# Two hybrid decoder layers: SSM, block attention, memory attention, gated feed-forward

A Trainium2 kernel in raw Bass, and a series of changes to it. Each change is traced through the code, then its result is given.

The kernel runs one instruction stream per engine inside a block, and only semaphores order the engines. SP loads weight units into four slots; ACT makes a rounded high part and DVE the remainder, and the tensor engine forms each weight product in three passes. In the SSD loop, pass j transposes tile j of `xbc` in `bank` 2, builds decay rows in banks 4 and 5, and two passes later multiplies into bank 3 or 6. `ssd_cb` uses bank 2 once per group of four tiles, and `ssd_ssq` sums a group's squares in bank 7 for the normalisation factor that ACT makes. `m_part` then accumulates the output projection in banks 4 to 7.

## The inputs

The reference program's inputs, by name, type and shape:

~~~text
x: float32 [1, 256, 1024]
mem: float32 [1, 256, 1024]
mix_pre_g: float32 [2, 1024]
mix_post_g: float32 [2, 1024]
ssm_w_in: float32 [1, 1024, 5152]
ssm_conv_w: float32 [1, 4, 3072]
ssm_conv_b: float32 [1, 3072]
ssm_dt_bias: float32 [1, 32]
ssm_a_log: float32 [1, 32]
ssm_d: float32 [1, 32]
ssm_norm_g: float32 [1, 2048]
ssm_w_out: float32 [1, 2048, 1024]
kv_norm_g: float32 [1024]
w_kv: float32 [1024, 2048]
moba_w_q: float32 [1, 1024, 1024]
moba_w_o: float32 [1, 1024, 1024]
rel_bias: float32 [32, 16]
mem_norm_g: float32 [1024]
mem_pre_g: float32 [2, 1024]
mem_post_g: float32 [2, 1024]
mem_w_q: float32 [2, 1024, 1024]
mem_w_kv: float32 [2, 1024, 2048]
mem_w_o: float32 [2, 1024, 1024]
ffn_pre_g: float32 [2, 1024]
ffn_post_g: float32 [2, 1024]
ffn_w_gu: float32 [2, 1024, 5632]
ffn_w_down: float32 [2, 2816, 1024]
~~~

## The kernel

This version passes the check below. Parts that the changes do not touch are left out, as marked.

~~~python
import math
from contextlib import ExitStack
import concourse.bass as bass
from concourse import mybir
F32, F32R, BF16 = mybir.dt.float32, mybir.dt.float32r, mybir.dt.bfloat16
ALU = mybir.AluOpType
ACT = mybir.ActivationFunctionType
AX = mybir.AxisListType
P = 128
D = 1024
S = 256
ST = S // P
KD = D // P
EPS = 1e-6
DI = 2 * D
SSM_HEADS, SSM_GROUPS, NSTATE, HD = 32, 4, 128, 64
XT = DI // P
CONV = DI + 2 * SSM_GROUPS * NSTATE
CT = CONV // P
GT = XT // SSM_GROUPS
TAPS = 4
DFF = 2816
FT = DFF // P
AH = 16
MH = 4
BUCKETS, MAX_DIST = 32, 128
SLOTS = 4
UNIT = 2048
TC = UNIT // KD
MR = UNIT // D
NEG = -1e30
G_ROW, D_ROW = 32, 64
CAUS = P + S
C_ID, C_TRI, C_CAUS, C_HOT, C_END = 0, P, P + S, 2 * P + S, 2 * P + 2 * S
MOBA_UNITS = [(name, i) for i in range(D // TC) for name in ("mk", "mv")]
KIND = {"xbc": "T", "z": "T", "w_out": "M", "k0": "T", "v0": "V", "q0": "T", "wo0": "M", "gu0": "T", "down0": "M",
        "mq": "T", "mk": "T", "mv": "V", "mo": "M", "k1": "T", "v1": "V", "q1": "T", "wo1": "M", "gu1": "T", "down1": "M"}
PIECES = [
# ... lines 39 to 43 left out
LAG = 2
WARM = [10, 6]
BLAG = 1
CB_STEP = 2
SSD_FILLS = {1: ("k0", 0, 0), 3: ("k0", 0, 1), 4: ("k0", 1, 0), 6: ("k0", 1, 1), 7: ("k0", 2, 0), 9: ("k0", 2, 1),
             10: ("k0", 3, 0), 12: ("k0", 3, 1), 13: ("v0", 0, 0), 15: ("v0", 0, 1), 16: ("v0", 1, 0), 17: ("v0", 1, 1)}
U = {}
NAME_OF = []
# ... lines 52 to 55 left out
NUNITS = len(NAME_OF)
SSD_SPLITS = {}
# ... lines 58 to 60 left out
def freed_by(name, i):
    if name == "params" or name == "xbc":
        return "dve"
    if name in ("gu0", "gu1"):
        return "dve" if i % 2 else "act"
    return "act"
BANKED = [("params", 0)] + [n for n in NAME_OF if KIND[n[0]] != "M"]
V_OF = {n: v for v, n in enumerate(BANKED)}
FREED = []
# ... lines 70 to 74 left out
def reversed_last(ap):
    dims = [list(d) for d in ap.ap]
    step, n = dims[-1]
    dims[-1] = [-step, n]
    return bass.AP(ap.tensor, ap.offset + step * (n - 1), dims)
def program(nc, A, out):
    bias_rows = nc.dram_tensor("bias_rows", [AH, 3 * P], F32).ap()
    def row_tiles(w, k0, k, c0, c):
        return w[k0 * P:(k0 + k) * P, c0:c0 + c].rearrange("(k p) n -> p k n", p=P)
# ... lines 84 to 106 left out
    with ExitStack() as ctx:
        at = [16512]
        def place(name, shape, dtype, offset=None):
            size = math.prod(shape[1:]) * (2 if dtype == BF16 else 4)
            where = at[0] if offset is None else offset
            if offset is None:
                at[0] += -(-size // 32) * 32
            return nc.alloc_sbuf_tensor_at(name, shape, dtype, offset=where)
        def sem(name):
            return ctx.enter_context(nc.semaphore(name))
# ... lines 117 to 140 left out
        PHASE = 49152
# ... lines 142 to 168 left out
        def shared(name, shape, dtype, offset):
            t = place(name, shape, dtype, scratch + offset)
            return t, offset + math.prod(shape[1:]) * (2 if dtype == BF16 else 4)
# ... lines 172 to 195 left out
        bank = ctx.enter_context(nc.psum_tensor("bank", [P, 8, 512], F32))
# ... lines 197 to 240 left out
        class Own:
            def __init__(self, eng, s):
                self.eng, self.sem, self.n = eng, s, 0
            def mark(self, ins):
                ins.then_inc(self.sem, 1)
                self.n += 1
            def wait(self, i=0, per=0):
                self.eng.wait_ge(self.sem, self.n + i * per if per else self.n)
        TURN_GAIN = [A["mix_pre_g"][0], A["mem_norm_g"], A["mem_pre_g"][0], A["ffn_pre_g"][0],
                     A["mix_pre_g"][1], A["kv_norm_g"], A["mem_pre_g"][1], A["ffn_pre_g"][1]]
        POST_GAIN = [A["mix_post_g"][0], A["mem_post_g"][0], A["ffn_post_g"][0],
                     A["mix_post_g"][1], A["mem_post_g"][1], A["ffn_post_g"][1]]
        POST_TURN = [2, 3, 4, 6, 7, None]
        M_OF_POST = ["w_out", "wo0", "down0", "mo", "wo1", "down1"]
        def stat_col(n, t, after):
            return 4 + 4 * n + (2 * t + after if POST_TURN[n] is not None else t)
        def last_unit(name):
            return max(u for (n, _), u in U.items() if n == name)
        def units_ahead(n):
            last = last_unit(M_OF_POST[n])
            return last + (2 if last + 1 < NUNITS and NAME_OF[last + 1][0] == "gu1" else 3)
        def added(k):
            return (GT - 1) * (k // GT) + k % GT
        def every_row(row):
            return bass.AP(row.tensor, row.offset, [[0, P]] + [list(d) for d in row.ap])
        block = ctx.enter_context(nc.Block())
        @block.sync
        def _(sp):
            def load(u):
                name, i = NAME_OF[u]
                if u >= SLOTS:
                    sp.wait_ge(w_used, u - SLOTS + 1)
                src = unit_source(name, i)
                dst = raw[:, u % SLOTS, :].rearrange("p (k n) -> p k n", n=src.shape[-1])
                sp.dma_start(dst, src).then_inc(w_loaded[u % SLOTS], 16)
            for t in range(ST):
                sp.dma_start(x[:, t, :], A["x"][0, t * P:(t + 1) * P, :]).then_inc(x_loaded[t], 16)
            sp.dma_start(pre_row[:], every_row(TURN_GAIN[0])).then_inc(pre_first, 16)
            sp.dma_start(const[:, 0:P], A["consts"][:, 0:P]).then_inc(ident_loaded, 16)
            load(0)
            sp.wait_ge(par_cleared, 1)
            sp.dma_start(par_rows[0:TAPS * CT, 0, :], A["ssm_conv_w"][0].rearrange("k (c p) -> (k c) p", p=P)).then_inc(par_loaded, 16)
            sp.dma_start(par_rows[0:CT, 1, :], A["ssm_conv_b"][0].rearrange("(c p) -> c p", p=P)).then_inc(par_loaded, 16)
            sp.dma_start(par_rows[G_ROW:G_ROW + XT, 1, :], A["ssm_norm_g"][0].rearrange("(c p) -> c p", p=P)).then_inc(par_loaded, 16)
            sp.dma_start(d_pair[D_ROW:D_ROW + XT, :], A["ssm_d"][0].rearrange("(c e) -> c e", e=2)).then_inc(par_loaded, 16)
            load(1)
            sp.dma_start(const[:, P:C_HOT], A["consts"][:, P:C_HOT]).then_inc(const_loaded, 16)
# ... lines 288 to 338 left out
        def _(pe):
            ident = const[:, C_ID:C_ID + P]
            tri_ones = const[:, C_TRI:C_TRI + S]
            def product(dst, passes, first, last):
                for n, (a, b) in enumerate(passes):
                    ins = pe.matmul(dst, a, b, start=first and n == 0, stop=last and n == len(passes) - 1,
                                    skip_group_check=True)
                return ins
            def t_unit(slot, b, act_hi, act_lo, halves=range(2)):
                for c in halves:
                    for k in range(KD):
                        cols = slice(k * TC + c * P, k * TC + (c + 1) * P)
                        wh, wl = hi[:, slot, cols], lo[:, slot, cols]
                        ins = product(bank[:, b, c * S:(c + 1) * S],
                                      [(wh, act_hi[:, k, :]), (wh, act_lo[:, k, :]), (wl, act_hi[:, k, :])],
                                      k == 0, k == KD - 1)
                return ins
            def v_unit(slot, b, act_hi, act_lo, halves=range(2)):
                for t in halves:
                    for k in range(KD):
                        cols = slice(k * TC, (k + 1) * TC)
                        ah, al = act_hi[:, k, t * P:(t + 1) * P], act_lo[:, k, t * P:(t + 1) * P]
                        ins = product(bank[:, b, t * TC:(t + 1) * TC],
                                      [(ah, hi[:, slot, cols]), (ah, lo[:, slot, cols]), (al, hi[:, slot, cols])],
                                      k == 0, k == KD - 1)
                return ins
            def banked(name, i, act_hi, act_lo, free=None):
                u, v = U[(name, i)], V_OF[(name, i)]
                e, n = free or FREED[v - 2]
                pe.wait_ge(t_out[e], n)
                pe.wait_ge(w_lo_done, u + 1)
                f = t_unit if KIND[name] == "T" else v_unit
                f(u % SLOTS, v % 2, act_hi, act_lo).then_inc(w_used, 1)
            def fill(name, *units):
                for i in units:
                    banked(name, i, memT_hi, memT_lo)
            def fill_half(name, i, half):
                u, v = U[(name, i)], V_OF[(name, i)]
                if half == 0:
                    e, n = FREED[v - 2]
                    pe.wait_ge(t_out[e], n)
                    pe.wait_ge(w_lo_done, u + 1)
                f = t_unit if KIND[name] == "T" else v_unit
                ins = f(u % SLOTS, v % 2, memT_hi, memT_lo, [half])
                if half:
                    ins.then_inc(w_used, 1)
            def loop_t(name, iters, free_of_slot):
                u0, v0 = U[(name, 0)], V_OF[(name, 0)]
                for e, n in FREED[v0 - 2:v0]:
                    pe.wait_ge(t_out[e], n)
                with pe.Fori(0, iters) as i:
                    for j in range(5):
                        if j:
                            e, n = free_of_slot(j, i)
                            pe.wait_ge(t_out[e], n)
                        if j < 4:
                            pe.wait_ge(w_lo_done, i * 4 + (u0 + j + 1))
                            t_unit((u0 + j) % SLOTS, (v0 + j) % 2, actT_hi, actT_lo).then_inc(w_used, 1)
            def m_part(name, act_hi, act_lo, ready):
                n = last_unit(name) - U[(name, 0)] + 1
                steps = [(i, t) for i in range(n - 2) for t in range(ST)] + [(i, t) for t in range(ST) for i in (n - 2, n - 1)]
                for i, t in steps:
                    u = U[(name, i)]
                    if t == 0:
                        ready(i)
                        pe.wait_ge(w_lo_done, u + 1)
                    for r in range(MR):
                        k = i * MR + r
                        ah, al = act_hi[:, k, t * P:(t + 1) * P], act_lo[:, k, t * P:(t + 1) * P]
                        for half in range(2):
                            cols = slice(r * D + half * 512, r * D + half * 512 + 512)
                            wh, wl = hi[:, u % SLOTS, cols], lo[:, u % SLOTS, cols]
                            ins = product(bank[:, 4 + 2 * t + half, :], [(ah, wh), (ah, wl), (al, wh)],
                                          k == 0, k == n * MR - 1)
                    if t == ST - 1:
                        ins.then_inc(w_used, 1)
                    elif i == n - 1:
                        ins.then_inc(m_half, 1)
            def turn(k, name=None, i=0):
                if name:
                    fill(name, i)
                for t in range(ST):
                    if name and t:
                        fill_half(name, i + 1, 0)
                    pe.wait_ge(u_ready, 2 * k + t + 1)
                    for half in range(2):
                        for q in range(4):
                            c = (half * 4 + q) * P
                            ins = pe.transpose(bank[:, 4 + 2 * t + half, q * P:(q + 1) * P], ntmp[:, t, c:c + P], ident)
                        ins.then_inc(turned, 1)
                if name:
                    fill_half(name, i + 1, 1)
            def turn_done(k):
                pe.wait_ge(turn_lo, 4 * k + 4)
            def warm(n):
                with pe.Fori(0, n):
                    for _ in range(4):
                        pe.matmul(bank[:, 2, 0:S], cum3[:, 0:P], cum3[:, 0:S], start=True, stop=True, skip_group_check=True)
# ... lines 437 to 446 left out
            def steps():
                pe.wait_ge(dtw_lo_done, 1)
                for k in range(KD):
                    ins = product(bank[0:SSM_HEADS, 6, 0:S],
                                  [(dtw_hi[:, k, :], actT_hi[:, k, :]), (dtw_hi[:, k, :], actT_lo[:, k, :]), (dtw_lo[:, k, :], actT_hi[:, k, :])],
                                  k == 0, k == KD - 1)
                ins.then_inc(dt_mm, 1)
            def steps_turned():
                pe.wait_ge(dt_copied, 1)
                for t in range(ST):
                    ins = pe.transpose(bank[:, 7, t * SSM_HEADS:(t + 1) * SSM_HEADS], dt_heads[0:SSM_HEADS, t * P:(t + 1) * P],
                                       ident[0:SSM_HEADS, 0:SSM_HEADS])
                ins.then_inc(dt_turned, 1)
# ... lines 460 to 467 left out
            def cumulate():
# ... lines 469 to 476 left out
                product(bank[0:3 * SSM_HEADS, 3, 0:S], [(three[0], tri_ones)], True, False)
                product(bank[0:3 * SSM_HEADS, 3, P:S], [(three[1], tri_ones[:, 0:P])], False, True).then_inc(cum_mm, 1)
            for i in range(DI // TC):
                banked("z", i, actT_hi, actT_lo, FREED[V_OF[("xbc", 9)]] if i < 2 else None)
# ... lines 481 to 487 left out
                if i == 4:
                    cumulate()
                if i == 6:
                    pe.wait_ge(rows_loaded, 64)
                    pe.wait_ge(cum_ready, 1)
                    product(bank[0:AH, 2, 0:S], [(relb[:], hot[:])], True, True).then_inc(brow_mm, 1)
            turn_done(1)
            pe.wait_ge(conv_silu, CT // 2)
            def ssd_y(j):
                g = j // GT
                pe.wait_ge(mt_ready, j + 1)
                if j >= 2:
                    pe.wait_ge(y_ready, j - 1)
                for e in range(2):
                    rows = slice(e * HD, (e + 1) * HD)
                    pe.matmul(bank[rows, 3 + j % 2 * 3, 0:S], xtok[:, j % 3, 0, rows], mt[:, j % 3, e, 0:S],
                              start=True, stop=False, skip_group_check=True)
                    ins = pe.matmul(bank[rows, 3 + j % 2 * 3, P:S], xtok[:, j % 3, 1, rows], mt[:, j % 3, e, S:CAUS],
                                    start=False, stop=True, skip_group_check=True)
                ins.then_inc(y_mm, 1)
            def ssd_ssq(g):
                if g:
                    pe.wait_ge(rs_ready, g)
                pe.wait_ge(ysum_added, (GT - 1) * (g + 1))
                product(bank[:, 7, 0:S], [(tri_ones[:, P:S], ysum[:, g % 2, :])], True, True).then_inc(ssq_mm, 1)
            def ssd_cb(g):
                Bt, Ct = xbc[:, XT + g, :], xbc[:, XT + SSM_GROUPS + g, :]
                product(bank[:, 2, 0:S], [(Bt[:, 0:P], Ct)], True, True)
                product(bank[:, 2, S:CAUS], [(Bt[:, P:S], Ct[:, P:S])], True, True).then_inc(cb_mm, 1)
            pe.wait_ge(brow_ready, 1)
            ssd_cb(0)
            for j in range(XT + LAG + 2):
                if j < XT:
                    g = j // GT
                    if j == 0 or j % GT == CB_STEP + 1 and g + 1 < SSM_GROUPS:
                        pe.wait_ge(cb_ready, g + 2 if j else 1)
                    if j:
                        pe.wait_ge(xtok_ready, j)
                    for t in range(ST):
                        ins = pe.transpose(bank[:, 2, t * P:(t + 1) * P], xbc[:, j, t * P:(t + 1) * P], ident)
                    ins.then_inc(xtok_mm, 1)
                    for e in range(2):
                        h = 2 * j + e
                        if h >= 2:
                            pe.wait_ge(decay_ready, h - 1)
                        one = sel_bf[:, h:h + 1].broadcast_to([P, P])
                        row = bank[:, 4 + h % 2, 0:CAUS]
                        pe.matmul(row, one, cum3[:], start=True, stop=False, skip_group_check=True)
                        diagonal = row.rearrange("p (b n) -> p b n", n=P)[:, 0:3:2, :]
                        pe.matmul(diagonal, id_bf[:], mask_bf[:], start=False, stop=True, skip_group_check=True).then_inc(row_mm, 1)
                    if j % GT == CB_STEP and g + 1 < SSM_GROUPS:
                        pe.wait_ge(xtok_ready, j + 1)
                        ssd_cb(g + 1)
                if j > LAG + 1 and (j - LAG - 2) % GT == GT - 1:
                    ssd_ssq((j - LAG - 2) // GT)
                if j < XT:
                    if j in SSD_FILLS:
                        fill_half(*SSD_FILLS[j])
                if LAG <= j < XT + LAG:
                    ssd_y(j - LAG)
                if j >= XT and j in SSD_FILLS:
                    fill_half(*SSD_FILLS[j])
            pe.wait_ge(rs_ready, SSM_GROUPS)
            m_part("w_out", y_hi, y_lo, lambda i: pe.wait_ge(y_lo_done, i * MR // GT + 1))
            turn(2, "v0", 2)
            def memory_attention(layer):
                h0 = layer * MH
                query = f"q{layer}"
                def scores(h):
                    for name, i in ((f"k{layer}", 3), (f"v{layer}", 3), (query, h))[0 if h == 0 else 2:]:
                        e, n = FREED[V_OF[(name, i)]]
                        pe.wait_ge(t_out[e], n)
                    b = 4 + h % 2
                    if h >= 2:
                        pe.wait_ge(a_exp, h0 + h - 1)
                    for t in range(ST):
                        for kk in range(2):
                            ins = pe.matmul(bank[:, b, t * S:(t + 1) * S], qT[:, 2 * h + kk, t * P:(t + 1) * P],
                                            memK[:, 2 * h + kk, :], start=kk == 0, stop=kk == 1, skip_group_check=True)
                    ins.then_inc(a_mm, 1)
                banked(query, 0, actT_hi, actT_lo)
                for s in range(MH + 2):
                    if s + 1 < MH:
                        banked(query, s + 1, actT_hi, actT_lo)
                        scores(s)
                    if s + 2 == MH:
                        scores(MH - 1)
                    if 1 <= s <= MH:
                        h = s - 1
                        pe.wait_ge(a_norm, h0 + h + 1)
                        if h >= 2:
                            pe.wait_ge(a_probT, h0 + h - 1)
                        for m in range(ST):
                            for t in range(ST):
                                ins = pe.transpose(bank[:, 6 + h % 2, m * S + t * P:m * S + (t + 1) * P],
                                                   prob[:, h % 2, t, m * P:(m + 1) * P], ident)
                        ins.then_inc(a_turned, 1)
                    if s >= 2:
                        h = s - 2
                        pe.wait_ge(a_probT, h0 + h + 1)
                        if h >= 2:
                            pe.wait_ge(a_lo, h0 + h - 1)
                        for d in range(2):
                            for m in range(ST):
                                c = (2 * h + d) * P
                                ins = pe.matmul(bank[:, 2 + h % 2, d * S:(d + 1) * S], memV[:, m, c:c + P],
                                                probT[:, h % 2, m, :], start=m == 0, stop=m == 1, skip_group_check=True)
                        ins.then_inc(a_out, 1)
            def qkv(name):
                for i in range(4):
                    banked(name, i, actT_hi, actT_lo)
            def feed_forward(layer):
                name = f"gu{layer}"
                a0, d0 = FREED[V_OF[(name, 0)]][1] - 1, FREED[V_OF[(name, 1)]][1] - 1
                loop_t(name, 5, lambda j, i: (("act", "dve")[j % 2], i * 2 + ((a0, d0)[j % 2] + j // 2)))
                for i in (20, 21):
                    banked(name, i, actT_hi, actT_lo)
                m_part(f"down{layer}", hT_hi, hT_lo, lambda i: pe.wait_ge(h_lo, 11 * layer + i + 1))
            turn_done(2)
            memory_attention(0)
            m_part("wo0", actT_hi, actT_lo, lambda i: pe.wait_ge(a_lo, i + 1))
            turn(3, "k1", 0)
            turn_done(3)
# ... lines 611 to 619 left out
            for s in range(pairs + BLAG + 1):
# ... lines 621 to 644 left out
                if s > BLAG:
# ... lines 646 to 656 left out
                    ins.then_inc(b_out, 1)
            m_part("mo", oT_hi, oT_lo, lambda i: pe.wait_ge(b_lo, 2 * i + 2))
            turn(6, "v1", 2)
            turn_done(6)
            memory_attention(1)
            m_part("wo1", actT_hi, actT_lo, lambda i: pe.wait_ge(a_lo, MH + i + 1))
            turn(7)
            turn_done(7)
            feed_forward(1)
        @block.scalar
        def _(act):
            own = Own(act, act_step)
            done = [0]
            def hi_unit(u, i=0, per=0):
                count = 16 * (u // SLOTS + 1)
                act.wait_ge(w_loaded[u % SLOTS], i * 16 + count if per else count)
                act.activation(hi[:, u % SLOTS, :], raw[:, u % SLOTS, :], ACT.Copy).then_inc(w_hi_done, 1)
            def hi_part(u, part):
                assert u == done[0]
# ... lines 676 to 684 left out
            def hi_upto(u):
                while done[0] <= min(u, NUNITS - 1):
                    hi_unit(done[0])
                    done[0] += 1
            def statistic(c, t, src):
                act.activation(ntmp[:, t, :], src, ACT.Square, accum_out=stats[:, 0, c:c + 1]).then_inc(sum_ready, 1)
                act.wait_ge(sum_ready, c + 1)
                own.mark(act.activation(stats[:, 1, c:c + 1], stats[:, 0, c:c + 1], ACT.Ln, bias=eps_col, scale=1.0 / D))
                own.wait()
                act.activation(stats[:, 2, c:c + 1], stats[:, 1, c:c + 1], ACT.Exp, scale=-0.5).then_inc(stat_ready, 1)
            def turn(k, dst):
                for t in range(ST):
                    for half in range(2):
                        act.wait_ge(turned, 4 * k + 2 * t + half + 1)
                        act.activation(dst[:, half * 4:half * 4 + 4, t * P:(t + 1) * P],
                                       bank[:, 4 + 2 * t + half, :].rearrange("p (q n) -> p q n", n=P),
                                       ACT.Copy).then_inc(turn_hi, 1)
            def tiles(b):
                return bank[:, b, :].rearrange("p (c n) -> p c n", n=S)
            def copy_out(name, i):
# ... lines 705 to 713 left out
                else:
                    dst = dst[:, 2 * i:2 * i + 2, :]
                act.activation(dst, src, ACT.Copy).then_inc(t_out["act"], 1)
            def copies(name, *units):
                for i in units:
                    hi_upto(U[(name, i)] + 2)
                    copy_out(name, i)
            def m_part(name):
                hi_upto(last_unit(name) + 1)
            def norms(n):
# ... lines 724 to 748 left out
            def silu_conv(i, j):
                act.wait_ge(t_out["dve"], i * 4 + (j + 2))
                act.activation(xbc[:, bass.ds(i * 8 + 2 * j, 2), :], conv_acc[:, j % 2], ACT.Silu).then_inc(conv_silu, 1)
            with act.Fori(0, 3) as i:
                for j in range(4):
# ... lines 754 to 764 left out
            act.wait_ge(dtw_loaded, 16)
            act.activation(dtw_hi[:], dtw[:], ACT.Copy).then_inc(dtw_hi_done, 1)
            for i in range(DI // TC):
                hi_upto(U[("z", i)] + 2)
                if i == 1:
                    act.wait_ge(dt_mm, 1)
                    act.activation(dt_heads[0:SSM_HEADS, :], bank[0:SSM_HEADS, 6, 0:S], ACT.Copy).then_inc(dt_copied, 1)
                act.wait_ge(w_used, U[("z", i)] + 1)
                act.activation(z[:, 2 * i:2 * i + 2, :], tiles(V_OF[("z", i)] % 2), ACT.Silu).then_inc(t_out["act"], 1)
                if i == 2:
                    act.preload_act_table_set("natural_log_exp_and_others")
                    act.wait_ge(mem_loaded, 16)
                    for t in range(ST):
                        statistic(2 + t, t, memV[:, t, :])
                    act.wait_ge(dt_biased, 1)
                    own.mark(act.activation(dtc[:, 2], dtc[:, 1], ACT.Abs))
                    own.wait()
                    own.mark(act.activation(dtc[:, 3], dtc[:, 2], ACT.Exp, scale=-1.0))
                    own.wait()
                    act.activation(dtc[:, 4], dtc[:, 3], ACT.Ln, bias=one_col)
                    act.activation(dt_row[:, 1, :], dt_row[:, 1, :], ACT.Exp).then_inc(dt_logged, 1)
                    act.wait_ge(dt_ready, 1)
                    act.activation(dtc[:, 3], dtc[:, 4], ACT.Ln).then_inc(dt_ln, 1)
                    act.preload_act_table_set("silu_and_others")
                if i == 4:
                    turn(1, memT_hi)
                if i == 5:
                    act.wait_ge(cum_mm, 1)
                    act.activation(cum3[0:3 * SSM_HEADS, 0:S], bank[0:3 * SSM_HEADS, 3, 0:S], ACT.Copy).then_inc(cum_hi, 1)
            def copy_cb(g):
                act.wait_ge(cb_mm, g + 1)
                act.activation(cbT[:, g % 2, :], bank[:, 2, 0:CAUS], ACT.Copy).then_inc(cb_ready, 1)
            copy_cb(0)
            act.preload_act_table_set("natural_log_exp_and_others")
            for j in range(XT + LAG + 3):
                c = j - LAG
                if j < XT:
                    g = j // GT
                    act.wait_ge(xtok_mm, j + 1)
                    act.activation(xtok[:, j % 3], bank[:, 2, 0:S].rearrange("p (t n) -> p t n", n=P), ACT.Copy).then_inc(xtok_ready, 1)
                    if j >= 3:
                        act.wait_ge(y_mm, j - 2)
                    for h in (2 * j, 2 * j + 1):
                        act.wait_ge(row_mm, h + 1)
                        row, decay = bank[:, 4 + h % 2, :], mt[:, j % 3, h % 2, :]
                        act.activation(decay[:, 0:S], row[:, 0:S], ACT.Exp, bias=dtc[:, 7, 0, h:h + 1])
                        act.activation(decay[:, S:CAUS], row[:, S:CAUS], ACT.Exp, bias=dtc[:, 7, 1, h:h + 1]).then_inc(decay_ready, 1)
                    if j % GT == CB_STEP and g + 1 < SSM_GROUPS:
                        copy_cb(g + 1)
                if 1 <= c <= XT:
                    k = c - 1
                    act.wait_ge(y_ready, c)
                    if k % GT == 0:
                        if k >= 2 * GT:
                            act.wait_ge(ssq_mm, k // GT - 1)
                        square = ysum[:, k // GT % 2, :]
                    else:
                        if k > 2:
                            act.wait_ge(ysum_added, added(k - 2))
                        square = ysq[:, k % 2, :]
                    act.activation(square, z[:, k, :], ACT.Square).then_inc(ysq_ready, 1)
                if c > 1 and c % GT == 1:
                    act.wait_ge(ssq_mm, c // GT)
                    own.mark(act.activation(rs[:, 0, :], bank[:, 7, 0:S], ACT.Ln, bias=eps_col, scale=1.0 / (GT * P)))
                    own.wait()
                    act.activation(rs[:, 1, :], rs[:, 0, :], ACT.Exp, scale=-0.5).then_inc(rs_ready, 1)
                if c > 2 and c % GT == 2:
                    g = c // GT - 1
                    act.wait_ge(yn_ready, g + 1)
                    act.activation(y_hi[:, g * GT:(g + 1) * GT, :], z[:, g * GT:(g + 1) * GT, :], ACT.Copy).then_inc(y_hi_done, 1)
                if j in SSD_SPLITS:
                    hi_part(*SSD_SPLITS[j])
                if j in SSD_FILLS:
                    name, i, half = SSD_FILLS[j]
                    if half:
                        if name == "k0" and i == 0:
                            act.wait_ge(brow_stored, 16)
                        copy_out(name, i)
            m_part("w_out")
            norms(0)
            copy_out("v0", 2)
            turn(2, actT_hi)
            copy_out("v0", 3)
            def memory_attention(layer):
                copies(f"q{layer}", 0)
                for s in range(MH + 3):
                    if s + 1 < MH:
                        copies(f"q{layer}", s + 1)
                    if s < MH:
                        n, b = layer * MH + s, 4 + s % 2
                        act.wait_ge(a_neg, n + 1)
                        for t in range(ST):
                            col = 2 * s + t
                            ins = act.activation(prob[:, s % 2, t, :], bank[:, b, t * S:(t + 1) * S], ACT.Exp,
                                                 bias=mstat[:, 1, col:col + 1], scale=(D // MH) ** -0.5,
                                                 accum_out=mstat[:, 2, col:col + 1])
                        ins.then_inc(a_exp, 1)
                    if s >= 3:
                        h = s - 3
                        act.wait_ge(a_out, layer * MH + h + 1)
                        act.activation(actT_hi[:, 2 * h:2 * h + 2, :], tiles(2 + h % 2), ACT.Copy).then_inc(a_hi, 1)
                    if 1 <= s <= MH:
                        act.wait_ge(a_turned, layer * MH + s)
                        act.activation(probT[:, (s - 1) % 2], tiles(6 + (s - 1) % 2), ACT.Copy).then_inc(a_probT, 1)
            def feed_forward(layer):
                name = f"gu{layer}"
# ... lines 871 to 873 left out
                def unit(j, i, per, tile):
                    hi_unit(u0 + 2 + j, i, per)
                    act.wait_ge(w_used, i * 4 + (u0 + j + 1) if per else u0 + j + 1)
                    if j % 2 == 0:
                        act.activation(gate[:, j // 2 % 2], tiles((v0 + j) % 2), ACT.Silu).then_inc(t_out["act"], 1)
                    else:
                        act.wait_ge(t_out["dve"], i * 2 + (d0 + j // 2 + 1) if per else d0 + j // 2 + 1)
                        act.activation(hT_hi[:, tile, :], hval[:, j // 2 % 2], ACT.Copy).then_inc(h_hi, 1)
                with act.Fori(0, 5) as i:
                    for j in range(4):
# ... lines 884 to 906 left out
            for s in range(pairs + BLAG + 2):
# ... lines 908 to 920 left out
                if s > BLAG + 1:
                    p = s - BLAG - 2
                    act.wait_ge(b_out, p + 1)
                    src = reversed_last(bank[:, 2 + p % 2, 0:S].rearrange("p (t n) -> p t n", n=P))
                    act.activation(oT_hi[:, p, :].rearrange("p (t n) -> p t n", n=P), src, ACT.Copy).then_inc(b_hi, 1)
                if BLAG <= s < pairs + BLAG:
                    p = s - BLAG
                    act.wait_ge(b_turned, p + 1)
                    act.activation(scT[:, p % 2], bank[:, 6:8, 0:CAUS], ACT.Copy).then_inc(b_probT, 1)
                if s == pairs:
                    hi_upto(U[unit] + 2)
# ... lines 932 to 944 left out
        def _(dve):
            own = Own(dve, dve_step)
            done = [0]
            def lo_unit(u, i=0, per=0):
                dve.wait_ge(w_hi_done, i * 4 + (u + 1) if per else u + 1)
                s = u % SLOTS
                dve.tensor_tensor(lo[:, s, :], raw[:, s, :], hi[:, s, :].bitcast(F32), ALU.subtract).then_inc(w_lo_done, 1)
# ... lines 952 to 963 left out
            def lo_upto(u):
                while done[0] <= min(u, NUNITS - 1):
                    lo_unit(done[0])
                    done[0] += 1
            def tiles(b):
                return bank[:, b, :].rearrange("p (c n) -> p c n", n=S)
            def inverse_rms(c):
                total, _, r, v, step, result = [stats[:, n, c:c + 1] for n in range(6)]
                dve.wait_ge(sum_ready, c + 1)
                own.mark(dve.tensor_scalar(v, total, -0.5 / D, -0.5 * EPS, ALU.mult, ALU.add))
                own.wait()
                dve.wait_ge(stat_ready, c + 1)
                own.mark(dve.scalar_tensor_tensor(out=step, in0=r, scalar=v, in1=r, op0=ALU.mult, op1=ALU.mult))
                own.wait()
                own.mark(dve.tensor_scalar(result, step, 1.5, r, ALU.add, ALU.mult))
                own.wait()
            def normalise(k, c, t, src, fresh=True):
                if fresh:
                    inverse_rms(c)
                if t == 0:
                    dve.wait_ge(*((pre_loaded, 16 * k) if k else (pre_first, 16)))
                dve.scalar_tensor_tensor(out=ntmp[:, t, :], in0=src[:, t, :], scalar=stats[:, 5, c:c + 1],
                                         in1=pre_row[:], op0=ALU.mult, op1=ALU.mult).then_inc(u_ready, 1)
            def turn(k, dst_hi, dst_lo):
                for t in range(ST):
                    for half in range(2):
                        dve.wait_ge(turn_hi, 4 * k + 2 * t + half + 1)
                        part = (slice(None), slice(half * 4, half * 4 + 4), slice(t * P, (t + 1) * P))
                        dve.tensor_tensor(dst_lo[part], bank[:, 4 + 2 * t + half, :].rearrange("p (q n) -> p q n", n=P),
                                          dst_hi[part].bitcast(F32), ALU.subtract).then_inc(turn_lo, 1)
            def m_part(name):
                lo_upto(last_unit(name) + 1)
            def update(n):
# ... lines 997 to 1009 left out
            def fills(name, *units):
                for i in units:
                    lo_upto(U[(name, i)] + 2)
            dve.memset(par_rows[:], 0.0).then_inc(par_cleared, 1)
            dve.memset(eps_col, EPS).then_inc(eps_made, 1)
            own.mark(dve.memset(cum3[:], 0.0))
            own.wait()
# ... lines 1017 to 1020 left out
            d_rows = slice(D_ROW, D_ROW + XT)
            dve.tensor_copy(par_rows[d_rows, 1, :].rearrange("c (e n) -> c e n", e=2), d_pair[d_rows, :].unsqueeze(2).broadcast_to([XT, 2, HD])).then_inc(consts_made, 1)
            turn(0, actT_hi, actT_lo)
            lo_part(0, 0)
# ... lines 1025 to 1028 left out
            dve.tensor_copy(gT[:], bank[:, 3, P + G_ROW:P + G_ROW + XT])
            dve.tensor_copy(dT[:], bank[:, 3, P + D_ROW:P + D_ROW + XT]).then_inc(t_out["dve"], 1)
            lo_upto(1)
            dve.wait_ge(const_loaded, 16)
# ... lines 1033 to 1039 left out
            def steps_biased():
                dve.wait_ge(dt_turned, 1)
                dve.wait_ge(rows_loaded, 64)
                own.mark(dve.memset(brows[:, S:3 * P], NEG))
                bias_row = dt_row[:, 0:1, :].broadcast_to([P, ST, SSM_HEADS])
                dt_raw = bank[:, 7, 0:ST * SSM_HEADS].rearrange("p (t h) -> p t h", t=ST)
                dve.tensor_tensor(dtc[:, 1], dt_raw, bias_row, ALU.add).then_inc(dt_biased, 1)
# ... lines 1047 to 1119 left out
            for j in range(XT + LAG + 3):
                c = j - LAG
                if j < XT:
                    g = j // GT
                    if j % GT == 0:
                        dve.wait_ge(cb_ready, g + 1)
                    dve.wait_ge(decay_ready, 2 * j + 2)
                    dve.tensor_tensor(mt[:, j % 3], mt[:, j % 3], cbT[:, g % 2:g % 2 + 1, :].broadcast_to([P, 2, CAUS]),
                                      ALU.mult).then_inc(mt_ready, 1)
                if 0 <= c < XT:
# ... lines 1130 to 1132 left out
                    own.wait()
                    dve.tensor_tensor(z[:, c, :], z[:, c, :], xbc[:, c, :], ALU.mult).then_inc(y_ready, 1)
                if c > 1 and c % GT == 1:
                    g = c // GT - 1
                    dve.wait_ge(rs_ready, g + 1)
                    dve.wait_ge(y_ready, GT * (g + 1))
                    for k in range(g * GT, (g + 1) * GT):
                        ins = dve.scalar_tensor_tensor(out=z[:, k, :], in0=z[:, k, :], scalar=gT[:, k:k + 1],
                                                       in1=rs[:, 1, :], op0=ALU.mult, op1=ALU.mult)
                    ins.then_inc(yn_ready, 1)
                if c > 2 and c % GT == 2:
                    g = c // GT - 1
                    group = slice(g * GT, (g + 1) * GT)
                    dve.wait_ge(y_hi_done, g + 1)
                    dve.tensor_tensor(y_lo[:, group, :], z[:, group, :], y_hi[:, group, :].bitcast(F32), ALU.subtract).then_inc(y_lo_done, 1)
                if j - 1 in SSD_SPLITS:
                    lo_part(*SSD_SPLITS[j - 1])
# ... lines 1150 to 1152 left out
            def memory_attention(layer):
                scale = (D // MH) ** -0.5
                fills(f"q{layer}", 0)
                for s in range(MH + 3):
                    if s + 1 < MH:
                        fills(f"q{layer}", s + 1)
                    n = layer * MH + s
                    cols = slice(2 * s, 2 * s + 2)
                    if s < MH:
                        dve.wait_ge(a_mm, n + 1)
                        own.mark(dve.tensor_reduce(mstat[:, 0, cols], tiles(4 + s % 2), AX.X, ALU.max))
                        own.wait()
                        dve.tensor_scalar(mstat[:, 1, cols], mstat[:, 0, cols], -scale, None, ALU.mult).then_inc(a_neg, 1)
                    if s < MH:
                        dve.wait_ge(a_exp, n + 1)
                        own.mark(dve.reciprocal(mstat[:, 3, cols], mstat[:, 2, cols]))
                        own.wait()
                        for t in range(ST):
                            ins = dve.tensor_scalar(prob[:, s % 2, t, :], prob[:, s % 2, t, :], mstat[:, 3, 2 * s + t:2 * s + t + 1], None, ALU.mult)
                        ins.then_inc(a_norm, 1)
                    if s >= 3:
                        h = s - 3
                        dve.wait_ge(a_hi, layer * MH + h + 1)
                        dve.tensor_tensor(actT_lo[:, 2 * h:2 * h + 2, :], tiles(2 + h % 2),
                                          actT_hi[:, 2 * h:2 * h + 2, :].bitcast(F32), ALU.subtract).then_inc(a_lo, 1)
            def feed_forward(layer):
# ... lines 1179 to 1182 left out
                def unit(j, i, per, tile):
                    lo_unit(u0 + 2 + j, i, per)
                    if j % 2:
                        b = j // 2 % 2
                        dve.wait_ge(w_used, i * 4 + (u0 + j + 1) if per else u0 + j + 1)
                        dve.wait_ge(t_out["act"], i * 2 + (a0 + j // 2 + 1) if per else a0 + j // 2 + 1)
                        dve.tensor_tensor(hval[:, b], tiles((v0 + j) % 2), gate[:, b], ALU.mult).then_inc(t_out["dve"], 1)
                        dve.wait_ge(h_hi, i * 2 + (h0 + j // 2 + 1) if per else h0 + j // 2 + 1)
                        dve.tensor_tensor(hT_lo[:, tile, :], hval[:, b], hT_hi[:, tile, :].bitcast(F32), ALU.subtract).then_inc(h_lo, 1)
                with dve.Fori(0, 5) as i:
# ... lines 1193 to 1273 left out
_INS = ["x", "mem", "mix_pre_g", "mix_post_g", "ssm_w_in", "ssm_conv_w", "ssm_conv_b", "ssm_dt_bias", "ssm_a_log",
        "ssm_d", "ssm_norm_g", "ssm_w_out", "kv_norm_g", "w_kv", "moba_w_q", "moba_w_o", "rel_bias", "mem_norm_g",
        "mem_pre_g", "mem_post_g", "mem_w_q", "mem_w_kv", "mem_w_o", "ffn_pre_g", "ffn_post_g", "ffn_w_gu", "ffn_w_down"]
def kernel(**inputs):
# ... lines 1278 to 1284 left out
    A = {}
    for name in _INS + ["consts"]:
        a = arrays[f"in_{name}_dram"]
        A[name] = nc.dram_tensor(f"in_{name}_dram", a.shape, _mybir.dt.from_np(a.dtype), kind="ExternalInput").ap()
    out = nc.dram_tensor("out_0_dram", (1, S, D), F32, kind="ExternalOutput").ap()
# ... lines 1290 to 1293 left out
~~~

## The check

Each version is built for the chip and then run in the instruction-level simulator with its race detector on. The run must end, and the outputs must be finite and agree with the reference within bounds. A version can fail by a data race (a PSUM bank conflict among them), a semaphore race, a deadlock, NaN or inf, wrong values, a read of memory that it has not written, or a refusal by the build. The simulator fills memory that was never written with NaN and refuses most reads of bytes that still belong to an earlier tile.

## Change 1, to the kernel above

~~~diff
--- before.py
+++ after.py
@@ -259,6 +259,8 @@
         def units_ahead(n):
             last = last_unit(M_OF_POST[n])
             return last + (2 if last + 1 < NUNITS and NAME_OF[last + 1][0] == "gu1" else 3)
+        def ssq_bank(g):
+            return 2 if g == SSM_GROUPS - 1 else 7
         def added(k):
             return (GT - 1) * (k // GT) + k % GT
         def every_row(row):
@@ -394,7 +396,7 @@
                         if j < 4:
                             pe.wait_ge(w_lo_done, i * 4 + (u0 + j + 1))
                             t_unit((u0 + j) % SLOTS, (v0 + j) % 2, actT_hi, actT_lo).then_inc(w_used, 1)
-            def m_part(name, act_hi, act_lo, ready):
+            def m_part(name, act_hi, act_lo, ready, last_y=None):
                 n = last_unit(name) - U[(name, 0)] + 1
                 steps = [(i, t) for i in range(n - 2) for t in range(ST)] + [(i, t) for t in range(ST) for i in (n - 2, n - 1)]
                 for i, t in steps:
@@ -402,6 +404,8 @@
                     if t == 0:
                         ready(i)
                         pe.wait_ge(w_lo_done, u + 1)
+                    elif i == 0 and last_y:
+                        last_y()
                     for r in range(MR):
                         k = i * MR + r
                         ah, al = act_hi[:, k, t * P:(t + 1) * P], act_lo[:, k, t * P:(t + 1) * P]
@@ -506,25 +510,23 @@
                                     start=False, stop=True, skip_group_check=True)
                 ins.then_inc(y_mm, 1)
             def ssd_ssq(g):
-                if g:
+                if 0 < g < SSM_GROUPS - 1:
                     pe.wait_ge(rs_ready, g)
                 pe.wait_ge(ysum_added, (GT - 1) * (g + 1))
-                product(bank[:, 7, 0:S], [(tri_ones[:, P:S], ysum[:, g % 2, :])], True, True).then_inc(ssq_mm, 1)
+                product(bank[:, ssq_bank(g), 0:S], [(tri_ones[:, P:S], ysum[:, g % 2, :])], True, True).then_inc(ssq_mm, 1)
             def ssd_cb(g):
                 Bt, Ct = xbc[:, XT + g, :], xbc[:, XT + SSM_GROUPS + g, :]
                 product(bank[:, 2, 0:S], [(Bt[:, 0:P], Ct)], True, True)
                 product(bank[:, 2, S:CAUS], [(Bt[:, P:S], Ct[:, P:S])], True, True).then_inc(cb_mm, 1)
             pe.wait_ge(brow_ready, 1)
             ssd_cb(0)
-            for j in range(XT + LAG + 2):
+            for j in range(XT + LAG):
                 if j < XT:
                     g = j // GT
-                    if j == 0 or j % GT == CB_STEP + 1 and g + 1 < SSM_GROUPS:
-                        pe.wait_ge(cb_ready, g + 2 if j else 1)
                     if j:
                         pe.wait_ge(xtok_ready, j)
                     for t in range(ST):
-                        ins = pe.transpose(bank[:, 2, t * P:(t + 1) * P], xbc[:, j, t * P:(t + 1) * P], ident)
+                        ins = pe.transpose(bank[:, 7, S + t * P:S + (t + 1) * P], xbc[:, j, t * P:(t + 1) * P], ident)
                     ins.then_inc(xtok_mm, 1)
                     for e in range(2):
                         h = 2 * j + e
@@ -536,10 +538,8 @@
                         diagonal = row.rearrange("p (b n) -> p b n", n=P)[:, 0:3:2, :]
                         pe.matmul(diagonal, id_bf[:], mask_bf[:], start=False, stop=True, skip_group_check=True).then_inc(row_mm, 1)
                     if j % GT == CB_STEP and g + 1 < SSM_GROUPS:
-                        pe.wait_ge(xtok_ready, j + 1)
+                        pe.wait_ge(cb_ready, g + 1)
                         ssd_cb(g + 1)
-                if j > LAG + 1 and (j - LAG - 2) % GT == GT - 1:
-                    ssd_ssq((j - LAG - 2) // GT)
                 if j < XT:
                     if j in SSD_FILLS:
                         fill_half(*SSD_FILLS[j])
@@ -547,8 +547,15 @@
                     ssd_y(j - LAG)
                 if j >= XT and j in SSD_FILLS:
                     fill_half(*SSD_FILLS[j])
-            pe.wait_ge(rs_ready, SSM_GROUPS)
-            m_part("w_out", y_hi, y_lo, lambda i: pe.wait_ge(y_lo_done, i * MR // GT + 1))
+                if j > LAG + 1 and (j - LAG - 2) % GT == GT - 1:
+                    ssd_ssq((j - LAG - 2) // GT)
+            def w_out_ready(i):
+                if i == 0:
+                    pe.wait_ge(rs_ready, SSM_GROUPS - 1)
+                if i == 1:
+                    ssd_ssq(SSM_GROUPS - 1)
+                pe.wait_ge(y_lo_done, i * MR // GT + 1)
+            m_part("w_out", y_hi, y_lo, w_out_ready, last_y=lambda: pe.wait_ge(y_ready, XT))
             turn(2, "v0", 2)
             def memory_attention(layer):
                 h0 = layer * MH
@@ -794,14 +801,14 @@
             def copy_cb(g):
                 act.wait_ge(cb_mm, g + 1)
                 act.activation(cbT[:, g % 2, :], bank[:, 2, 0:CAUS], ACT.Copy).then_inc(cb_ready, 1)
+            act.preload_act_table_set("natural_log_exp_and_others")
             copy_cb(0)
-            act.preload_act_table_set("natural_log_exp_and_others")
             for j in range(XT + LAG + 3):
                 c = j - LAG
                 if j < XT:
                     g = j // GT
                     act.wait_ge(xtok_mm, j + 1)
-                    act.activation(xtok[:, j % 3], bank[:, 2, 0:S].rearrange("p (t n) -> p t n", n=P), ACT.Copy).then_inc(xtok_ready, 1)
+                    act.activation(xtok[:, j % 3], bank[:, 7, S:2 * S].rearrange("p (t n) -> p t n", n=P), ACT.Copy).then_inc(xtok_ready, 1)
                     if j >= 3:
                         act.wait_ge(y_mm, j - 2)
                     for h in (2 * j, 2 * j + 1):
@@ -825,7 +832,7 @@
                     act.activation(square, z[:, k, :], ACT.Square).then_inc(ysq_ready, 1)
                 if c > 1 and c % GT == 1:
                     act.wait_ge(ssq_mm, c // GT)
-                    own.mark(act.activation(rs[:, 0, :], bank[:, 7, 0:S], ACT.Ln, bias=eps_col, scale=1.0 / (GT * P)))
+                    own.mark(act.activation(rs[:, 0, :], bank[:, ssq_bank(c // GT - 1), 0:S], ACT.Ln, bias=eps_col, scale=1.0 / (GT * P)))
                     own.wait()
                     act.activation(rs[:, 1, :], rs[:, 0, :], ACT.Exp, scale=-0.5).then_inc(rs_ready, 1)
                 if c > 2 and c % GT == 2:
~~~

The change moves the `xtok` transposes to the upper half of `bank` 7, puts the last group's `ssd_ssq` in `bank` 2, and issues that last call inside `m_part`. Two things are to be checked: whether `ssd_ssq` and the `xtok` transposes can share `bank` 7 without disturbing each other, and whether the waits in `w_out_ready` and `last_y` cover all pending reads of banks 4 to 7.

`ssd_ssq(0)` ends the tensor engine's pass j = 7 and writes `bank[:, 7, 0:S]`. Earlier in that pass the transposes of tile 7 wrote the bank's upper half and raised `xtok_mm` to 8, on which ACT copies them into `xtok`. The columns are disjoint, but the Trainium skill's PSUM page forbids two engines in one bank and quadrant at once. Between transposes and sum the tensor engine waits for `decay_ready` 14, `mt_ready` 6, `y_ready` 4 and `ysum_added` 3; `fill_half` adds counts for weights and banks 0 and 1. `added(3)` is 3, the square that ACT makes in pass 6. `xtok_ready` 8 is asked for only in pass 8. So ACT's copy of pass 7 can read bank 7 while the sum is written, a collision on the chip too.

The second place holds. `rs_ready` 3 comes from ACT pass 15, behind its copy and its `Exp` reads of banks 4 and 5, and `y_ready` 16 frees bank 6 before t = 1 writes it. Those waits come long after pass 7.

Verdict: it fails with a data race.

Result: the version failed with a data race.

~~~text
PsumBankConflict: PSUM bank conflict (core 0): PE WRITE(bank) and the earlier Activation READ(bank) both use PSUM bank 7, partitions 0-31, and nothing orders them: the earlier instruction is Activation instruction #144 and engine PE is only synchronized with Activation instructions through #142. Two engines may not access one 2048-byte PSUM bank within the same 32-partition quadrant at the same time, reads included and whether or not their bytes overlap (here partitions 0-127 on Activation and 0-127 on PE): the bank is one single-ported RAM per partition and the hardware does not arbitrate. On trn2 the NEFF runs to completion and NRT reports TRAINIUM_NC_ERROR_TYPE_PSUM_COLLISION (NRT_EXEC_COMPLETED_WITH_ERR, code 1004), a colliding read can return corrupted data and a colliding Activation or DVE write is mostly dropped; measured for every pairing of a PE write, an Activation read or write and a DVE read or write in one block, clean across quadrants and across banks. Order the two with a semaphore wait, or put them on different banks. (neuron-cc's scheduler fences such pairs, in a pass concourse does not run; Tile serializes the accesses to each PSUM bank.)
[cut]
~~~

## Change 2, to the kernel above

~~~diff
--- before.py
+++ after.py
@@ -394,7 +394,7 @@
                         if j < 4:
                             pe.wait_ge(w_lo_done, i * 4 + (u0 + j + 1))
                             t_unit((u0 + j) % SLOTS, (v0 + j) % 2, actT_hi, actT_lo).then_inc(w_used, 1)
-            def m_part(name, act_hi, act_lo, ready):
+            def m_part(name, act_hi, act_lo, ready, last_y=None):
                 n = last_unit(name) - U[(name, 0)] + 1
                 steps = [(i, t) for i in range(n - 2) for t in range(ST)] + [(i, t) for t in range(ST) for i in (n - 2, n - 1)]
                 for i, t in steps:
@@ -402,6 +402,8 @@
                     if t == 0:
                         ready(i)
                         pe.wait_ge(w_lo_done, u + 1)
+                    elif i == 0 and last_y:
+                        last_y()
                     for r in range(MR):
                         k = i * MR + r
                         ah, al = act_hi[:, k, t * P:(t + 1) * P], act_lo[:, k, t * P:(t + 1) * P]
@@ -506,25 +508,24 @@
                                     start=False, stop=True, skip_group_check=True)
                 ins.then_inc(y_mm, 1)
             def ssd_ssq(g):
+                pe.wait_ge(cb_ready, min(g + 2, SSM_GROUPS))
                 if g:
                     pe.wait_ge(rs_ready, g)
                 pe.wait_ge(ysum_added, (GT - 1) * (g + 1))
-                product(bank[:, 7, 0:S], [(tri_ones[:, P:S], ysum[:, g % 2, :])], True, True).then_inc(ssq_mm, 1)
+                product(bank[:, 2, 0:S], [(tri_ones[:, P:S], ysum[:, g % 2, :])], True, True).then_inc(ssq_mm, 1)
             def ssd_cb(g):
                 Bt, Ct = xbc[:, XT + g, :], xbc[:, XT + SSM_GROUPS + g, :]
                 product(bank[:, 2, 0:S], [(Bt[:, 0:P], Ct)], True, True)
                 product(bank[:, 2, S:CAUS], [(Bt[:, P:S], Ct[:, P:S])], True, True).then_inc(cb_mm, 1)
             pe.wait_ge(brow_ready, 1)
             ssd_cb(0)
-            for j in range(XT + LAG + 2):
+            for j in range(XT + LAG):
                 if j < XT:
                     g = j // GT
-                    if j == 0 or j % GT == CB_STEP + 1 and g + 1 < SSM_GROUPS:
-                        pe.wait_ge(cb_ready, g + 2 if j else 1)
                     if j:
                         pe.wait_ge(xtok_ready, j)
                     for t in range(ST):
-                        ins = pe.transpose(bank[:, 2, t * P:(t + 1) * P], xbc[:, j, t * P:(t + 1) * P], ident)
+                        ins = pe.transpose(bank[:, 7, t * P:(t + 1) * P], xbc[:, j, t * P:(t + 1) * P], ident)
                     ins.then_inc(xtok_mm, 1)
                     for e in range(2):
                         h = 2 * j + e
@@ -547,8 +548,15 @@
                     ssd_y(j - LAG)
                 if j >= XT and j in SSD_FILLS:
                     fill_half(*SSD_FILLS[j])
-            pe.wait_ge(rs_ready, SSM_GROUPS)
-            m_part("w_out", y_hi, y_lo, lambda i: pe.wait_ge(y_lo_done, i * MR // GT + 1))
+                if j > LAG + 1 and (j - LAG - 2) % GT == GT - 1:
+                    ssd_ssq((j - LAG - 2) // GT)
+            def w_out_ready(i):
+                if i == 0:
+                    pe.wait_ge(xtok_ready, XT)
+                if i == 1:
+                    ssd_ssq(SSM_GROUPS - 1)
+                pe.wait_ge(y_lo_done, i * MR // GT + 1)
+            m_part("w_out", y_hi, y_lo, w_out_ready, last_y=lambda: pe.wait_ge(y_ready, XT))
             turn(2, "v0", 2)
             def memory_attention(layer):
                 h0 = layer * MH
@@ -794,14 +802,14 @@
             def copy_cb(g):
                 act.wait_ge(cb_mm, g + 1)
                 act.activation(cbT[:, g % 2, :], bank[:, 2, 0:CAUS], ACT.Copy).then_inc(cb_ready, 1)
+            act.preload_act_table_set("natural_log_exp_and_others")
             copy_cb(0)
-            act.preload_act_table_set("natural_log_exp_and_others")
             for j in range(XT + LAG + 3):
                 c = j - LAG
                 if j < XT:
                     g = j // GT
                     act.wait_ge(xtok_mm, j + 1)
-                    act.activation(xtok[:, j % 3], bank[:, 2, 0:S].rearrange("p (t n) -> p t n", n=P), ACT.Copy).then_inc(xtok_ready, 1)
+                    act.activation(xtok[:, j % 3], bank[:, 7, 0:S].rearrange("p (t n) -> p t n", n=P), ACT.Copy).then_inc(xtok_ready, 1)
                     if j >= 3:
                         act.wait_ge(y_mm, j - 2)
                     for h in (2 * j, 2 * j + 1):
@@ -825,7 +833,7 @@
                     act.activation(square, z[:, k, :], ACT.Square).then_inc(ysq_ready, 1)
                 if c > 1 and c % GT == 1:
                     act.wait_ge(ssq_mm, c // GT)
-                    own.mark(act.activation(rs[:, 0, :], bank[:, 7, 0:S], ACT.Ln, bias=eps_col, scale=1.0 / (GT * P)))
+                    own.mark(act.activation(rs[:, 0, :], bank[:, 2, 0:S], ACT.Ln, bias=eps_col, scale=1.0 / (GT * P)))
                     own.wait()
                     act.activation(rs[:, 1, :], rs[:, 0, :], ACT.Exp, scale=-0.5).then_inc(rs_ready, 1)
                 if c > 2 and c % GT == 2:
~~~

The change gives `bank` 7 to the `xtok` transposes, puts `ssd_ssq` in `bank` 2 beside `ssd_cb`, and issues the last `ssd_ssq` inside `m_part`. Two things are to be checked: whether `ssd_ssq` writes `bank` 2 only after `copy_cb` has read the newest `ssd_cb` product, and whether `ssd_cb` writes `bank` 2 only after the `Ln` into `rs` has read the earlier sum.

The tensor engine issues `ssd_cb(2)` at j = 6, a sum of group 0 at j = 7 and `ssd_cb(3)` at j = 10. The sum waits for `ysum_added` 3, and `added(3)` is 3: the square of tile 3, which ACT makes in pass 6 behind `copy_cb(2)`. The newest product has been read. `ssd_cb(3)` waits for `xtok_ready` 11, a copy three ACT passes after the `Ln` of pass 7. Both orders hold.

The diff, however, adds `ssd_ssq((j - LAG - 2) // GT)` at the end of the pass and leaves the same call ahead of the fills. At j = 7 group 0 is therefore summed twice. The first issue makes `ssq_mm` 1, which lets ACT's `Ln` read `bank[:, 2, 0:S]`. `ssd_y(5)` then waits for `mt_ready` 6 and `y_ready` 4. The second issue needs `cb_ready` 2 and `ysum_added` 3, both already reached, and `if g:` skips `rs_ready`. Its matmul can write bank 2 while the `Ln` reads it. `ssq_mm` also runs ahead of the later groups, but those `Ln` reads come after pass 7.

Verdict: it fails with a data race.

Result: the version failed with a data race.

~~~text
PsumBankConflict: PSUM bank conflict (core 0): PE WRITE(bank) and the earlier Activation READ(bank) both use PSUM bank 2, partitions 0-31, and nothing orders them: the earlier instruction is Activation instruction #150 and engine PE is only synchronized with Activation instructions through #142. Two engines may not access one 2048-byte PSUM bank within the same 32-partition quadrant at the same time, reads included and whether or not their bytes overlap (here partitions 0-127 on Activation and 0-127 on PE): the bank is one single-ported RAM per partition and the hardware does not arbitrate. On trn2 the NEFF runs to completion and NRT reports TRAINIUM_NC_ERROR_TYPE_PSUM_COLLISION (NRT_EXEC_COMPLETED_WITH_ERR, code 1004), a colliding read can return corrupted data and a colliding Activation or DVE write is mostly dropped; measured for every pairing of a PE write, an Activation read or write and a DVE read or write in one block, clean across quadrants and across banks. Order the two with a semaphore wait, or put them on different banks. (neuron-cc's scheduler fences such pairs, in a pass concourse does not run; Tile serializes the accesses to each PSUM bank.)
[cut]
~~~

## Change 3, to the kernel above

~~~diff
--- before.py
+++ after.py
@@ -394,7 +394,7 @@
                         if j < 4:
                             pe.wait_ge(w_lo_done, i * 4 + (u0 + j + 1))
                             t_unit((u0 + j) % SLOTS, (v0 + j) % 2, actT_hi, actT_lo).then_inc(w_used, 1)
-            def m_part(name, act_hi, act_lo, ready):
+            def m_part(name, act_hi, act_lo, ready, last_y=None):
                 n = last_unit(name) - U[(name, 0)] + 1
                 steps = [(i, t) for i in range(n - 2) for t in range(ST)] + [(i, t) for t in range(ST) for i in (n - 2, n - 1)]
                 for i, t in steps:
@@ -402,6 +402,8 @@
                     if t == 0:
                         ready(i)
                         pe.wait_ge(w_lo_done, u + 1)
+                    elif i == 0 and last_y:
+                        last_y()
                     for r in range(MR):
                         k = i * MR + r
                         ah, al = act_hi[:, k, t * P:(t + 1) * P], act_lo[:, k, t * P:(t + 1) * P]
@@ -509,7 +511,7 @@
                 if g:
                     pe.wait_ge(rs_ready, g)
                 pe.wait_ge(ysum_added, (GT - 1) * (g + 1))
-                product(bank[:, 7, 0:S], [(tri_ones[:, P:S], ysum[:, g % 2, :])], True, True).then_inc(ssq_mm, 1)
+                product(bank[:, 2, 0:S], [(tri_ones[:, P:S], ysum[:, g % 2, :])], True, True).then_inc(ssq_mm, 1)
             def ssd_cb(g):
                 Bt, Ct = xbc[:, XT + g, :], xbc[:, XT + SSM_GROUPS + g, :]
                 product(bank[:, 2, 0:S], [(Bt[:, 0:P], Ct)], True, True)
@@ -536,10 +538,10 @@
                         diagonal = row.rearrange("p (b n) -> p b n", n=P)[:, 0:3:2, :]
                         pe.matmul(diagonal, id_bf[:], mask_bf[:], start=False, stop=True, skip_group_check=True).then_inc(row_mm, 1)
                     if j % GT == CB_STEP and g + 1 < SSM_GROUPS:
-                        pe.wait_ge(xtok_ready, j + 1)
+                        pe.wait_ge(cb_ready, g + 1)
+                        if g > 1:
+                            pe.wait_ge(rs_ready, g - 1)
                         ssd_cb(g + 1)
-                if j > LAG + 1 and (j - LAG - 2) % GT == GT - 1:
-                    ssd_ssq((j - LAG - 2) // GT)
                 if j < XT:
                     if j in SSD_FILLS:
                         fill_half(*SSD_FILLS[j])
~~~

The change points `ssd_ssq` at `bank` 2, removes its call from the SSD loop, replaces the wait before `ssd_cb`, and adds a `last_y` argument to `m_part`. Two things are to be checked: whether every wait on `ssq_mm` has an increment that satisfies it, and whether `ssd_cb` writes `bank` 2 only after the copy into `xtok` has read the transposes there.

`ssq_mm` is raised by the matmul in `ssd_ssq`; the diff deletes the loop's call and adds none. ACT asks for `ssq_mm` 1 at c = 5, its pass j = 7, against a count of 0, so that wait is never met. The `m_part("w_out", ...)` call is unchanged and leaves `last_y` as None. This stop lies in pass 7, and the second place is reached in pass 2.

In pass 2 the transposes of tile 2 fill `bank[:, 2, t * P:(t + 1) * P]` for both t and raise `xtok_mm` to 3, on which ACT's copy into `xtok` reads those 256 columns. The tensor engine goes on to its decay rows, waiting for `decay_ready` 3 and 4, both from ACT pass 1. Then `pe.wait_ge(cb_ready, g + 1)` asks for 1, a count already required at j = 0. The deleted line asked for `xtok_ready` 3, the end of the copy. `ssd_cb(1)` now writes columns 0 to 383 of bank 2 with nothing ordering it against the copy: the two engines can collide in the bank, and the transposes can be overwritten unread.

Verdict: it fails with a data race.

Result: the version failed with a data race.

~~~text
PsumBankConflict: PSUM bank conflict (core 0): Activation READ(bank) and the earlier PE WRITE(bank) both use PSUM bank 2, partitions 0-31, and nothing orders them: the earlier instruction is PE instruction #1136 and engine Activation is only synchronized with PE instructions through #1130. Two engines may not access one 2048-byte PSUM bank within the same 32-partition quadrant at the same time, reads included and whether or not their bytes overlap (here partitions 0-127 on PE and 0-127 on Activation): the bank is one single-ported RAM per partition and the hardware does not arbitrate. On trn2 the NEFF runs to completion and NRT reports TRAINIUM_NC_ERROR_TYPE_PSUM_COLLISION (NRT_EXEC_COMPLETED_WITH_ERR, code 1004), a colliding read can return corrupted data and a colliding Activation or DVE write is mostly dropped; measured for every pairing of a PE write, an Activation read or write and a DVE read or write in one block, clean across quadrants and across banks. Order the two with a semaphore wait, or put them on different banks. (neuron-cc's scheduler fences such pairs, in a pass concourse does not run; Tile serializes the accesses to each PSUM bank.)
[cut]
~~~

## Change 4, to the kernel above

~~~diff
--- before.py
+++ after.py
@@ -394,7 +394,7 @@
                         if j < 4:
                             pe.wait_ge(w_lo_done, i * 4 + (u0 + j + 1))
                             t_unit((u0 + j) % SLOTS, (v0 + j) % 2, actT_hi, actT_lo).then_inc(w_used, 1)
-            def m_part(name, act_hi, act_lo, ready):
+            def m_part(name, act_hi, act_lo, ready, last_y=None):
                 n = last_unit(name) - U[(name, 0)] + 1
                 steps = [(i, t) for i in range(n - 2) for t in range(ST)] + [(i, t) for t in range(ST) for i in (n - 2, n - 1)]
                 for i, t in steps:
@@ -402,6 +402,8 @@
                     if t == 0:
                         ready(i)
                         pe.wait_ge(w_lo_done, u + 1)
+                    elif i == 0 and last_y:
+                        last_y()
                     for r in range(MR):
                         k = i * MR + r
                         ah, al = act_hi[:, k, t * P:(t + 1) * P], act_lo[:, k, t * P:(t + 1) * P]
@@ -506,25 +508,24 @@
                                     start=False, stop=True, skip_group_check=True)
                 ins.then_inc(y_mm, 1)
             def ssd_ssq(g):
+                pe.wait_ge(cb_ready, min(g + 3, SSM_GROUPS))
                 if g:
                     pe.wait_ge(rs_ready, g)
                 pe.wait_ge(ysum_added, (GT - 1) * (g + 1))
-                product(bank[:, 7, 0:S], [(tri_ones[:, P:S], ysum[:, g % 2, :])], True, True).then_inc(ssq_mm, 1)
+                product(bank[:, 2, 0:S], [(tri_ones[:, P:S], ysum[:, g % 2, :])], True, True).then_inc(ssq_mm, 1)
             def ssd_cb(g):
                 Bt, Ct = xbc[:, XT + g, :], xbc[:, XT + SSM_GROUPS + g, :]
                 product(bank[:, 2, 0:S], [(Bt[:, 0:P], Ct)], True, True)
                 product(bank[:, 2, S:CAUS], [(Bt[:, P:S], Ct[:, P:S])], True, True).then_inc(cb_mm, 1)
             pe.wait_ge(brow_ready, 1)
             ssd_cb(0)
-            for j in range(XT + LAG + 2):
+            for j in range(XT + LAG):
                 if j < XT:
                     g = j // GT
-                    if j == 0 or j % GT == CB_STEP + 1 and g + 1 < SSM_GROUPS:
-                        pe.wait_ge(cb_ready, g + 2 if j else 1)
                     if j:
                         pe.wait_ge(xtok_ready, j)
                     for t in range(ST):
-                        ins = pe.transpose(bank[:, 2, t * P:(t + 1) * P], xbc[:, j, t * P:(t + 1) * P], ident)
+                        ins = pe.transpose(bank[:, 7, t * P:(t + 1) * P], xbc[:, j, t * P:(t + 1) * P], ident)
                     ins.then_inc(xtok_mm, 1)
                     for e in range(2):
                         h = 2 * j + e
@@ -536,10 +537,10 @@
                         diagonal = row.rearrange("p (b n) -> p b n", n=P)[:, 0:3:2, :]
                         pe.matmul(diagonal, id_bf[:], mask_bf[:], start=False, stop=True, skip_group_check=True).then_inc(row_mm, 1)
                     if j % GT == CB_STEP and g + 1 < SSM_GROUPS:
-                        pe.wait_ge(xtok_ready, j + 1)
+                        pe.wait_ge(cb_ready, g + 1)
+                        if g > 1:
+                            pe.wait_ge(rs_ready, g - 1)
                         ssd_cb(g + 1)
-                if j > LAG + 1 and (j - LAG - 2) % GT == GT - 1:
-                    ssd_ssq((j - LAG - 2) // GT)
                 if j < XT:
                     if j in SSD_FILLS:
                         fill_half(*SSD_FILLS[j])
@@ -547,8 +548,15 @@
                     ssd_y(j - LAG)
                 if j >= XT and j in SSD_FILLS:
                     fill_half(*SSD_FILLS[j])
-            pe.wait_ge(rs_ready, SSM_GROUPS)
-            m_part("w_out", y_hi, y_lo, lambda i: pe.wait_ge(y_lo_done, i * MR // GT + 1))
+                if j > LAG + 1 and (j - LAG - 2) % GT == GT - 1:
+                    ssd_ssq((j - LAG - 2) // GT)
+            def w_out_ready(i):
+                if i == 0:
+                    pe.wait_ge(xtok_ready, XT)
+                if i == 1:
+                    ssd_ssq(SSM_GROUPS - 1)
+                pe.wait_ge(y_lo_done, i * MR // GT + 1)
+            m_part("w_out", y_hi, y_lo, w_out_ready, last_y=lambda: pe.wait_ge(y_ready, XT))
             turn(2, "v0", 2)
             def memory_attention(layer):
                 h0 = layer * MH
@@ -794,14 +802,14 @@
             def copy_cb(g):
                 act.wait_ge(cb_mm, g + 1)
                 act.activation(cbT[:, g % 2, :], bank[:, 2, 0:CAUS], ACT.Copy).then_inc(cb_ready, 1)
+            act.preload_act_table_set("natural_log_exp_and_others")
             copy_cb(0)
-            act.preload_act_table_set("natural_log_exp_and_others")
             for j in range(XT + LAG + 3):
                 c = j - LAG
                 if j < XT:
                     g = j // GT
                     act.wait_ge(xtok_mm, j + 1)
-                    act.activation(xtok[:, j % 3], bank[:, 2, 0:S].rearrange("p (t n) -> p t n", n=P), ACT.Copy).then_inc(xtok_ready, 1)
+                    act.activation(xtok[:, j % 3], bank[:, 7, 0:S].rearrange("p (t n) -> p t n", n=P), ACT.Copy).then_inc(xtok_ready, 1)
                     if j >= 3:
                         act.wait_ge(y_mm, j - 2)
                     for h in (2 * j, 2 * j + 1):
@@ -825,7 +833,7 @@
                     act.activation(square, z[:, k, :], ACT.Square).then_inc(ysq_ready, 1)
                 if c > 1 and c % GT == 1:
                     act.wait_ge(ssq_mm, c // GT)
-                    own.mark(act.activation(rs[:, 0, :], bank[:, 7, 0:S], ACT.Ln, bias=eps_col, scale=1.0 / (GT * P)))
+                    own.mark(act.activation(rs[:, 0, :], bank[:, 2, 0:S], ACT.Ln, bias=eps_col, scale=1.0 / (GT * P)))
                     own.wait()
                     act.activation(rs[:, 1, :], rs[:, 0, :], ACT.Exp, scale=-0.5).then_inc(rs_ready, 1)
                 if c > 2 and c % GT == 2:
~~~

The change gives `bank` 7 to the `xtok` transposes, puts `ssd_ssq` in `bank` 2 under new `cb_ready` and `rs_ready` waits, and issues its last call inside `m_part`. Two things are to be checked: whether `bank` 2 passes between `ssd_cb` and `ssd_ssq` only after each read, under waits that can be met, and whether `m_part` writes banks 4 to 7 only after their last SSD reads.

The tensor engine uses bank 2 in this order: `ssd_cb` 0, 1, 2, `ssd_ssq(0)` ending pass 7, `ssd_cb(3)` in pass 10, then sums 1 and 2 ending passes 11 and 15, and sum 3 in `w_out_ready(1)`. `ssd_cb(1)` and `ssd_cb(2)` wait for `cb_ready` 1 and 2, and sum 0 for 3, given in ACT pass 6. `ssd_cb(3)` waits for `rs_ready` 1, whose `Exp` follows the `Ln` through `own.wait()` in ACT pass 7. Sum 1 waits for `cb_ready` 4 from ACT pass 10. Sums 2 and 3 wait for `rs_ready` 2 and 3 from ACT passes 11 and 15. Each of these counts comes from a pass no later than the point that asks, and the `ysum_added` 12 of sum 3 from the square of ACT pass 18, ahead of the `Ln` of pass 19, so each can be met.

Banks 4 and 5 are last read by the `Exp` of h = 30 and 31. DVE waits for `decay_ready` 32 before `mt_ready` 16, which `ssd_y(15)` awaits ahead of `m_part`. Bank 7 is last read by the copy behind `xtok_ready` 16, awaited in `w_out_ready(0)`. Bank 6 is freed by `y_ready` 16, which `last_y` awaits before t = 1 writes banks 6 and 7.

Verdict: it passes the check.

Result: the version passed the check.

## Change 5, on top of change 4

~~~diff
--- before.py
+++ after.py
@@ -508,7 +508,7 @@
                                     start=False, stop=True, skip_group_check=True)
                 ins.then_inc(y_mm, 1)
             def ssd_ssq(g):
-                pe.wait_ge(cb_ready, min(g + 3, SSM_GROUPS))
+                pe.wait_ge(cb_ready, min(g + 2, SSM_GROUPS))
                 if g:
                     pe.wait_ge(rs_ready, g)
                 pe.wait_ge(ysum_added, (GT - 1) * (g + 1))
@@ -538,8 +538,6 @@
                         pe.matmul(diagonal, id_bf[:], mask_bf[:], start=False, stop=True, skip_group_check=True).then_inc(row_mm, 1)
                     if j % GT == CB_STEP and g + 1 < SSM_GROUPS:
                         pe.wait_ge(cb_ready, g + 1)
-                        if g > 1:
-                            pe.wait_ge(rs_ready, g - 1)
                         ssd_cb(g + 1)
                 if j < XT:
                     if j in SSD_FILLS:
~~~

The change lowers the `cb_ready` count that `ssd_ssq` waits for by one and removes the `rs_ready` wait before `ssd_cb`. Two things are to be checked: whether the remaining waits order `ssd_ssq` behind the `copy_cb` read of the newest product in `bank` 2, and whether they order `ssd_cb` behind the `Ln` that reads the earlier group's sum from `bank` 2.

`ssd_ssq(0)` ends pass 7, and the newest product in bank 2 is then `ssd_cb(2)` from pass 6. Its `cb_ready` wait is now 2, one short of that copy. It also waits for `ysum_added` 3, and `added(3)` is 3: the square of tile 3. ACT makes that square in pass 6 (c = 4) after `copy_cb(2)`, and the Trainium skill's PSUM page calls ScalarE's queue strict FIFO. For group 1, `ysum_added` 6 is `added(7)`, a square made in ACT pass 10 behind `copy_cb(3)`. Groups 2 and 3 wait for `cb_ready` 4, the last copy. So each sum follows the read.

Only `ssd_cb(3)`, in pass 10, has a sum before it; `ssd_cb(1)` and `ssd_cb(2)` are issued in passes 2 and 6, ahead of every `ssd_ssq`. That sum, group 0, is read by the `Ln` in ACT pass 7. Pass 10 of the tensor engine opens with `pe.wait_ge(xtok_ready, j)`, which asks for 10: the copy of ACT pass 9, two passes behind the `Ln`. The removed `rs_ready` wait repeated an order already in force.

Verdict: it passes the check.

Result: the version passed the check.
